# A change to a kernel

A Trainium2 kernel in Tile. Each change is traced through the code before it is run; then its result is given, and at the end why.

## The inputs

From the reference program:

~~~python
D_MODEL = 1024
BATCH = 1
SEQ = 1024
DEPTH = 1
GRID_W = 64
CTX_LEN = 256
LRU_WIDTH = 1280
LRU_BLOCKS = 16
LRU_BLOCK = LRU_WIDTH // LRU_BLOCKS
LRU_CONV = 4
LRU_C = 8.0
RWKV_HEAD = 64
RWKV_WIDTH = 1024
RWKV_HEADS = RWKV_WIDTH // RWKV_HEAD
LORA_W = 64
LORA_A = 64
LORA_G = 160
RWKV_IN = 3 * RWKV_WIDTH + 2 * LORA_W + 2 * LORA_A + LORA_G
N_IN = 2 * LRU_WIDTH + RWKV_IN + 2 * D_MODEL
D_FF = ((8 * D_MODEL // 3 + 255) // 256) * 256
RMS_EPS = 1e-6
GN_EPS = 64e-5
L2_EPS = 1e-12
kernel_name = 'hybrid_rglru_rwkv7_prefix_block'
~~~

The reference program's inputs, by name, type and shape:

~~~text
x: float32 [1, 1024, 1024]
c: float32 [1, 1024]
ctx: float32 [1, 256, 1024]
c_ctx: float32 [1024]
norm_mix_g: float32 [1, 1024]
norm_ffn_g: float32 [1, 1024]
w_mod: float32 [1, 1024, 6144]
b_mod: float32 [1, 6144]
w_in: float32 [1, 1024, 8096]
lru_conv_w: float32 [1, 2, 4, 1280]
lru_conv_b: float32 [1, 2, 1280]
lru_wa: float32 [1, 2, 16, 80, 80]
lru_ba: float32 [1, 2, 1280]
lru_wx: float32 [1, 2, 16, 80, 80]
lru_bx: float32 [1, 2, 1280]
lru_lambda: float32 [1, 2, 1280]
w_o_lru: float32 [1, 1280, 1024]
rwkv_mu: float32 [1, 2, 3488]
rwkv_w0: float32 [1, 2, 1024]
rwkv_w2: float32 [1, 2, 64, 1024]
rwkv_a0: float32 [1, 2, 1024]
rwkv_a2: float32 [1, 2, 64, 1024]
rwkv_g2: float32 [1, 160, 1024]
rwkv_k_k: float32 [1, 1024]
rwkv_k_a: float32 [1, 1024]
rwkv_r_k: float32 [1, 16, 64]
rwkv_ln_g: float32 [1, 1024]
rwkv_ln_b: float32 [1, 1024]
w_o_rwkv: float32 [1, 1024, 1024]
w_out: float32 [1, 1024, 1024]
w_ffn_in: float32 [1, 1024, 5632]
w_ffn_out: float32 [1, 2816, 1024]
norm_final_g: float32 [1024]
~~~

## The kernel

This version passes the check below. Parts that the changes do not touch are left out, as marked.

~~~python
import math
from contextlib import ExitStack
import concourse.bass as bass
import concourse.tile as tile
from concourse import mybir
from concourse._compat import with_exitstack
F32 = mybir.dt.float32
F32R = mybir.dt.float32r
AF = mybir.ActivationFunctionType
ALU = mybir.AluOpType
AX = mybir.AxisListType
PSUM = bass.MemoryType.PSUM
DRAM = bass.MemoryType.DRAM
P = 128
D = 1024
KD = D // P
SEQ = 1024
CTX = 256
T = SEQ + CTX
GRID_W = 64
ROWS = SEQ // GRID_W
LRU = 1280
LBLK = 16
LB = 80
NH = 16
NU = 2 * NH
NSTEP = T // 32
DFF = 2816
KF = DFF // P
# ... lines 30 to 32 left out
RMS_EPS = 1e-6
GN_EPS = 64e-5
L2_EPS = 1e-12
LAT = ((0, 512), (512, 512))
CTXS = ((SEQ, CTX),)
SEGS = LAT + CTXS
UX0, UY0, R0, K0, V0, WD0, AD0, GD0, GL0, GR0 = 0, 10, 20, 28, 36, 44, 45, 46, 47, 55
NOSYNC = mybir.DependencyInfo(mybir.DependencyClass.NoSync, mybir.DependencyReason.DATA)
class Ctx:
    act_last = None
    nheld = 0
    def act(self, *a, **b):
        ins = self.nc.scalar.activation(*a, **b).ins
        if self.act_last is not None:
            self.tc.add_manual_dep(ins, self.act_last, NOSYNC, reason="table order")
        self.act_last = ins.name
def bcast(ap, axis, n):
    a = ap.unsqueeze(axis)
    shape = list(a.shape)
    shape[axis] = n
    return a.to_broadcast(shape)
def split(nc, hi, lo, src, eng=None):
    nc.scalar.copy(hi, src)
    (eng or nc.vector).tensor_tensor(lo, src, hi.bitcast(F32), ALU.subtract)
def split2(nc, hi, lo, src, eng=None):
    nc.vector.tensor_copy(hi, src)
    (eng or nc.vector).tensor_tensor(lo, src, hi.bitcast(F32), ALU.subtract)
def load_split(k, src, n, tag, eng=None):
    nc = k.nc
    raw = k.wpool.tile([P, n], F32, name="wraw_" + tag, tag="wraw", bufs=k.wbufs[0])
    k.wlast = nc.sync.dma_start(raw, src).ins.name
    hi = k.wpool.tile([P, n], F32R, name="whi_" + tag, tag="whi", bufs=k.wbufs[1])
    lo = k.wpool.tile([P, n], F32R, name="wlo_" + tag, tag="wlo", bufs=k.wbufs[1])
    split(nc, hi, lo, raw, eng)
    return hi, lo
def mm3(nc, out, wh, wl, xh, xl, first, last):
    nc.tensor.matmul(out, wh, xh, start=first, stop=False)
    nc.tensor.matmul(out, wh, xl, start=False, stop=False)
    nc.tensor.matmul(out, wl, xh, start=False, stop=last)
def rstd_all(k, pool, psum, src, n, tag, bufs=2):
    nc = k.nc
    sq = pool.tile([P, KD, n], F32, name="sq_" + tag, tag="sq", bufs=bufs)
# ... lines 75 to 77 left out
    ss = psum.tile([P, 512], F32, name="ss_" + tag, tag="ss", bufs=k.ssbufs)
    nc.tensor.matmul(ss[:, 0:n], k.ones, sq[:, 0], start=True, stop=True)
    rt = pool.tile([P, n], F32, name="rt_" + tag, tag="rt", bufs=2)
    nc.scalar.activation(rt, ss[:, 0:n], AF.Sqrt, bias=k.eps_rms, scale=1.0 / D)
    rs = pool.tile([P, n], F32, name="rs_" + tag, tag="rstd", bufs=5)
    nc.vector.reciprocal(rs, rt)
    return rs
def modulated(k, pool, src, rs, n, gs, sh, hi, lo, tag, aside=()):
    nc = k.nc
    for kk in range(KD):
        t = pool(kk) if callable(pool) else pool.tile([P, n], F32, name=f"mt_{tag}_{kk}", tag="mt", bufs=4)
        if kk in aside:
            nc.scalar.activation(t, src[:, kk], AF.Identity, scale=gs[:, kk:kk + 1])
            nc.gpsimd.tensor_tensor(t, t, rs, ALU.mult)
        else:
            nc.vector.scalar_tensor_tensor(t, src[:, kk], gs[:, kk:kk + 1], rs, ALU.mult, ALU.mult)
        nc.scalar.activation(hi[:, kk], t, AF.Identity, bias=sh[:, kk:kk + 1])
        nc.vector.scalar_tensor_tensor(lo[:, kk], t, sh[:, kk:kk + 1], hi[:, kk].bitcast(F32), ALU.add, ALU.subtract)
def in_order(k, dma):
    if k.dma_last is not None:
        k.tc.add_manual_dep(dma.ins, k.dma_last, NOSYNC, reason="order")
    k.dma_last = dma.ins.name
def adaln_pe(k, pool, psum, t, cs):
    nc = k.nc
    wm = pool.tile([P, 2, D], F32, name=f"wm{t}", tag="wm", bufs=2)
    in_order(k, nc.sync.dma_start(wm, k.A["w_mod"][t:t + 2].rearrange("t p f -> p t f")))
    ps = psum.tile([P, 2, 2], F32, name=f"psmod{t}", tag="psmod", bufs=2)
    for i in range(2):
        for kk in range(KD):
            nc.tensor.matmul(ps[:, i], wm[:, i, kk * P:(kk + 1) * P], k.csil[:, kk], start=(kk == 0), stop=(kk == KD - 1))
    nc.vector.tensor_tensor(k.modv[:, t:t + 2], ps, bcast(k.bmod[:, t:t + 2], 2, 2), ALU.add)
def adaln_dve(k, pool, csb, t, cs, n=2):
    nc = k.nc
    wm = pool.tile([P, n, D], F32, name=f"wmt{t}", tag="wmt", bufs=2 if n > 1 else 1)
    in_order(k, nc.sync.dma_start(wm, k.A["w_modT"][t - 8:t - 8 + n].rearrange("t p f -> p t f")))
    for i in range(n):
        for c in cs:
            scr = wm[:, i]
            if c < len(cs) - 1:
                scr = pool.tile([P, D], F32, name=f"scr{t}_{i}_{c}", tag="scr", bufs=1)
            nc.vector.scalar_tensor_tensor(scr, wm[:, i], 1.0, csb[:, c], ALU.mult, ALU.mult, accum_out=k.modv[:, t + i, c:c + 1])
    for c in cs:
        nc.vector.tensor_tensor(k.modv[:, t:t + n, c], k.modv[:, t:t + n, c], k.bmod[:, t:t + n], ALU.add)
def silu_rows(k, pool, n):
    csb = pool.tile([P, n, D], F32, name="csb")
    k.nc.sync.dma_start(csb, bcast(k.A["c_rows"][0:n], 0, P))
    k.nc.scalar.activation(csb, csb, AF.Silu)
    return csb
def small(k, name, shape, pool=None):
    t = (pool or k.cpool).tile(shape, F32, name="c_" + name)
    k.nc.sync.dma_start(t, k.A[name])
    return t
def phase0(k):
# ... lines 131 to 137 left out
    k.ones = k.cpool.tile([P, P], F32, name="ones")
    nc.gpsimd.memset(k.ones, 1.0)
    k.eps_rms = k.cpool.tile([P, 1], F32, name="eps_rms")
    nc.gpsimd.memset(k.eps_rms, RMS_EPS)
    k.eps_gn = k.cpool.tile([P, 1], F32, name="eps_gn")
    nc.gpsimd.memset(k.eps_gn, GN_EPS)
    k.csil = k.cpool.tile([P, KD, 2], F32, name="csil")
    nc.scalar.activation(k.csil, cc, AF.Silu)
    k.modv = k.cpool.tile([P, 48, 2], F32, name="modv")
ASIDE = (3, 6)
P0ORDER = "x0 w0 x1 w1 w2 w3 x2 x3 x4".split()
def phase0_h(k):
    nc, A = k.nc, k.A
    with k.tc.tile_pool(name="p0", bufs=1) as pool, k.tc.tile_pool(name="ps0", bufs=1, space=PSUM) as ps:
# ... lines 152 to 154 left out
        for what in P0ORDER:
# ... lines 156 to 159 left out
            else:
                xs[s] = pool.tile([P, KD, 256], F32, name=f"xt{s}")
                in_order(k, nc.sync.dma_start(xs[s], A["ctxT"] if s == 4 else A["xT"][:, :, s * 256:(s + 1) * 256]))
                rs[s] = rstd_all(k, pool, ps, xs[s], 256, f"x{s}", 1)
        gs = k.cpool.tile([P, 2, KD], F32, name="gs_mix")
        sh = k.cpool.tile([P, 2, KD], F32, name="sh_mix")
# ... lines 166 to 171 left out
def inproj(k, m, ps, segs, mt=P, src=None):
    nc = k.nc
    src = k.A["w_in"][m] if src is None else src
    outs = [(ps.tile([P, 512], F32, name=f"pin{m}_{c}", tag="in", bufs=k.inbufs)[0:mt, 0:w], c, w) for c, w in segs]
    for f in range(2):
        n = KD // 2 * mt
        raw = k.wpool.tile([P, n], F32, name=f"wraw{m}_{f}", tag="wraw", bufs=2)
        nc.sync.dma_start(raw, src[:, f * n:(f + 1) * n])
        hi = k.wpool.tile([P, n], F32R, name=f"whi{m}_{f}", tag="whi", bufs=2)
        lo = k.wpool.tile([P, n], F32R, name=f"wlo{m}_{f}", tag="wlo", bufs=2)
# ... lines 182 to 193 left out
def phase_ux(k):
    nc = k.nc
    k.inbufs = 3
    with k.tc.tile_pool(name="pux", bufs=1) as pool, k.tc.tile_pool(name="psux", bufs=2, space=PSUM) as ps, \
            k.tc.tile_pool(name="pl1", bufs=1) as k.lpool1, k.tc.tile_pool(name="plru", bufs=4) as lp:
# ... lines 199 to 203 left out
        for m in range(10):
            outs = inproj(k, UX0 + m, k.psin, SEGS)
            u = pool.tile([P, T], F32, name=f"ux{m}", tag="ux")
            ul = u[:, 0:SEQ].rearrange("p (r c) -> p r c", c=GRID_W)
            for q in range(2):
                nc.scalar.copy(ul[:, :, 32 * q:32 * q + 32], outs[q][0].rearrange("p (c r) -> p r c", r=ROWS))
            nc.scalar.copy(u[:, SEQ:T], outs[2][0])
            nc.sync.dma_start(k.ux_d[m * P:(m + 1) * P, :], u)
            while done < LYIELD * (m * P // (2 * LT)) - 4:
# ... lines 213 to 216 left out
        for q in range(n):
# ... lines 218 to 221 left out
            for j in range(KD * q // n, KD * (q + 1) // n):
                outs = inproj(k, V0 + j, k.psin, SEGS)
                with k.tc.high_priority(offset=1500):
                    zv = pool.tile([P, T], F32, name=f"zv{j}", tag="ux")
                    shift(k, zv, held(k, outs, VEV), V0 + j - R0)
                v_rows(k, pool, ps, zv, j)
        for _ in bg:
# ... lines 229 to 231 left out
NFILL = 15
VEV = 2
INLO = 1
POFF = 400
def plain(k, start=0):
    jobs = [(UY0 + i, k.uy_d, i) for i in range(10)]
    jobs += [(GL0 + i, k.gl_d, i) for i in range(8)] + [(GR0 + i, k.gr_d, i) for i in range(8)]
    for m, dst, i in jobs[start:]:
        for o, c, w in inproj(k, m, k.psin, LAT):
            u = k.evp.tile([P, 512], F32, name=f"ev{m}_{c}", tag="ev", bufs=EVB)
            k.nc.scalar.copy(u, o)
            k.nc.sync.dma_start(dst[i * P:(i + 1) * P, c:c + w], u)
        yield
def prio_next(k, g, off):
    with k.tc.high_priority(offset=off):
        next(g, None)
def lru_consts(k):
# ... lines 249 to 256 left out
    w = k.lpool0.tile([LT, 5] + n[1:], F32, name="lt", tag="lt", bufs=1)
# ... lines 258 to 270 left out
    k.cpos = k.lpool1.tile(n, F32, name="cpos")
    nc.vector.scalar_tensor_tensor(k.cpos, p, 2.0, ab, ALU.mult, ALU.add)
    nc.vector.tensor_scalar(k.cpos, k.cpos, 8.0, None, ALU.mult)
    k.cneg = k.lpool1.tile(n, F32, name="cneg")
    nc.vector.tensor_scalar(k.cneg, k.cpos, -1.0, None, ALU.mult)
LT = 120
NT = 11
LQ = (CTXS[0], LAT[0], LAT[1])
LORD = ((0, 1, 2), (0, 2, 1))
LYIELD = 24
LRB = dict(lup=5, lxc=4, lg0=5, lg1=4, la=10, lh=4, ll=4, lst=4, gw=3, gwr=1, lho=1)
def lru_tiles(k, pool, ps):
    nc, act = k.nc, k.act
    def tile_(nm, tag, shape=(LT, 512), dt=F32):
        return pool.tile(list(shape), dt, name=nm, tag=tag, bufs=LRB[tag])
    rows = lambda t: min(LT, LRU - t * LT)
    def weights(t, d):
        gw = tile_(f"gw{t}_{d}", "gw", (LT, 3, 2 * LT), F32R)
        r = slice(0, rows(t))
        raw = tile_(f"gwr{t}_{d}", "gwr", (LT, 2, 2 * LT))
        nc.sync.dma_start(raw, k.A["lru_w"][t, d])
        nc.scalar.copy(gw[r, 0], raw[r, 0])
        nc.vector.tensor_tensor(gw[r, 1], raw[r, 0], gw[r, 0].bitcast(F32), ALU.subtract)
        if rows(t) == LT:
            nc.scalar.activation(gw[:, 2], raw[:, 1], AF.Identity, scale=k.lsel[:, 0:1])
            nc.vector.scalar_tensor_tensor(gw[:, 2], raw[:, 1], k.lsel[:, 1:2], gw[:, 2].bitcast(F32), ALU.mult, ALU.add)
        return gw
    def conv(p, d, q):
# ... lines 299 to 301 left out
        for t in ts(p):
# ... lines 303 to 314 left out
            for j in range(3):
                nc.vector.scalar_tensor_tensor(xc, tap(j), k.lcw[r, t, d, j:j + 1], xc, ALU.mult, ALU.add)
            out.append(xc)
        return out
    def gates(p, d, q, xcs, gws):
        w = LQ[q][1]
        hl = []
        for t, xc in zip(ts(p), xcs):
# ... lines 323 to 325 left out
            nc.vector.tensor_tensor(lo, xc, hi.bitcast(F32), ALU.subtract)
            hl.append((hi, lo))
        out = []
        for i, t in enumerate(ts(p)):
# ... lines 330 to 332 left out
            if rows(t) == LT:
                st = tile_(f"lst{t}_{d}_{q}", "lst", dt=F32R)[:, 0:w]
                c = slice(0, 40) if i == 0 else slice(80, LT)
                for x, y in enumerate((0, 1, 0)):
                    nc.sync.dma_start(st[40 * x:40 * x + 40].bitcast(F32), hl[1 - i][y][c].bitcast(F32))
                passes.append((2, st))
            pg = ps.tile([LT, 2, 512], F32, name=f"pg{t}_{d}_{q}", tag="pg", bufs=2)
            for g in range(2):
                for x, (v, m) in enumerate(passes):
                    nc.tensor.matmul(pg[r, g, 0:w], gw[r, v, g * LT:g * LT + rows(t)], m, start=(x == 0), stop=(x == len(passes) - 1))
            z = []
            for g, b in enumerate((k.lba, k.lbx)):
                y = tile_(f"lg{g}{t}_{d}_{q}", f"lg{g}")[r, 0:w]
                act(y, pg[r, g, 0:w], AF.Sigmoid, bias=b[r, t, d:d + 1])
                z.append(y)
            out.append([xcs[i]] + z)
        return out
    def rates(p, d, q, cur):
        w = LQ[q][1]
        for i, t in enumerate(ts(p)):
            r = slice(0, rows(t))
            xc, z, gi = cur[i]
            a = tile_(f"la{t}_{d}_{q}", "la")[r, 0:w]
            nc.gpsimd.tensor_tensor(gi, gi, xc, ALU.mult)
            act(a, z, AF.Exp, scale=k.cneg[r, t, d:d + 1])
            nc.gpsimd.tensor_tensor(xc, a, a, ALU.mult)
            act(z, z, AF.Tanh, scale=k.cpos[r, t, d:d + 1])
            nc.vector.scalar_tensor_tensor(z, xc, 1.0, z, ALU.add, ALU.mult)
            cur[i] = (a, z, gi)
    last, held_h, ho = {}, {}, {}
    def finish(p, d, q, cur):
        for a, s, gi in cur:
            act(s, s, AF.Sqrt)
        for i, t in enumerate(ts(p)):
            a, s, gi = cur[i]
            r, w = slice(0, rows(t)), LQ[q][1]
# ... lines 369 to 385 left out
    gws = None
    for n, u in enumerate(units):
        p, d, q = u
        if q == 0:
# ... lines 390 to 402 left out
KBB = 2
INDVE = 1
# ... lines 405 to 417 left out
def held(k, outs, n):
    out = []
    for i, (p, c, w) in enumerate(outs):
        if i < n:
            t = k.evp.tile([P, 512], F32, name=f"held{k.nheld}", tag="ev", bufs=EVB)[:, 0:w]
            k.nheld += 1
            k.nc.scalar.copy(t, p)
            p = t
        out.append((p, c, w))
    return out
def mu_consts(k):
    nc = k.nc
    k.mu = small(k, "mu", [P, 27, 2], k.hpool)
    k.mu2 = small(k, "mu2", [LORA_G2, 2], k.hpool)
    for n, mu, sh in (("cmu", k.mu, [P, 27]), ("cmu2", k.mu2, [LORA_G2, 1])):
        c = k.hpool.tile(sh, F32, name=n)
        flat = mu if len(mu.shape) == 3 else bcast(mu, 1, 1)
        nc.vector.tensor_reduce(c, flat, AX.X, ALU.add)
        nc.vector.tensor_scalar(c, c, -1.0, 1.0, ALU.mult, ALU.add)
        setattr(k, n, c)
def a2_consts(k):
    nc = k.nc
    k.blk2 = small(k, "blk2", [P, 2], k.c2pool)
    k.rkblk = small(k, "rkblk", [P, KD, 2], k.c2pool)
    k.kk_k = small(k, "rwkv_k_k", [P, KD], k.c2pool)
    k.ka = small(k, "rwkv_k_a", [P, KD], k.c2pool)
    k.ka1 = k.c2pool.tile([P, KD], F32, name="ka1")
    nc.vector.tensor_scalar(k.ka1, k.ka, -1.0, 1.0, ALU.mult, ALU.add)
    k.w0 = small(k, "rwkv_w0", [P, 2, KD], k.c2pool)
    k.a0 = small(k, "rwkv_a0", [P, 2, KD], k.c2pool)
def kk_norm(k, pool, ps, zk, u, parts):
    nc = k.nc
    ss = ps.tile([P, 8, 2], F32, name=f"kss{u}", tag="aux")
    for o, n, j in parts:
        sq = k.prep.tile([P, 512], F32, name=f"ksq{u}_{o}", tag="ksq", bufs=2)
        nc.scalar.activation(sq[:, 0:n], zk[:, o:o + n], AF.Square, scale=k.kk_k[:, j:j + 1])
        for t in range(n // P):
            nc.tensor.matmul(ss[:, o // P + t], sq[:, t * P:(t + 1) * P], k.blk2, start=True, stop=True)
    rt = k.prep.tile([P, 8, 2], F32, name=f"krt{u}", tag="krt", bufs=1)
    nc.scalar.activation(rt, ss, AF.Sqrt)
    nc.vector.tensor_scalar(rt, rt, L2_EPS, None, ALU.max)
    rr = k.prep.tile([P, 8, 2], F32, name=f"krr{u}", tag="krr", bufs=1)
    nc.vector.reciprocal(rr, rt)
    kk = pool.tile([P, SEQ], F32, name=f"kk{u}", tag="kk", bufs=2)
    for o, n, j in parts:
        rx = k.prep.tile([P, 4, 2, 64], F32, name=f"krx{u}_{o}", tag="ksq", bufs=2)
        nc.scalar.copy(rx[:, 0:n // P], bcast(rr[:, o // P:o // P + n // P], 3, 64))
        pb = ps.tile([P, 512], F32, name=f"kpb{u}_{o}", tag="aux")
        for t in range(n // P):
            nc.tensor.transpose(pb[:, t * P:(t + 1) * P], rx[:, t].rearrange("p a b -> p (a b)"), k.ident)
        nc.vector.scalar_tensor_tensor(kk[:, o:o + n], zk[:, o:o + n], k.kk_k[:, j:j + 1], pb[:, 0:n], ALU.mult, ALU.mult)
    return kk
def v_rows(k, pool, ps, zv, j):
    nc = k.nc
    for o, n in SEGS:
        nt = n // P
        vt = pool.tile([P, 4, P], F32, name=f"vt{j}_{o}", tag="vt")
        pv = ps.tile([P, 4, P], F32, name=f"pv{j}_{o}", tag="aux", bufs=1)
        for t in range(nt):
            nc.tensor.transpose(pv[:, t], zv[:, o + t * P:o + (t + 1) * P], k.ident)
        nc.scalar.copy(vt[:, 0:nt], pv[:, 0:nt])
        nc.sync.dma_start(k.v_d.rearrange("(t p) c -> p t c", p=P)[:, o // P:o // P + nt, j * P:(j + 1) * P], vt[:, 0:nt])
def step_of(d, c):
    lat = SEQ // 32
    c = c + 8 if c < lat else c - lat
    return c if d == 0 else (7 - c if c < 8 else 47 - c)
def steps(ap, d, c, n, by=1, base=0):
    a = step_of(d, c) - base
    return ap[a::(by if d == 0 else -by)][0:n]
def wkv_operands(k, pool, ps, u, zr, zk, kk, ws, bc):
    nc = k.nc
    n = 256
    def place(i):
        return (4 * u + i, SEQ) if u < 2 else (u - 2, i * n)
    def gates(i):
# ... lines 493 to 496 left out
        for d in range(2):
            G = k.gpad[d][k.gturn % 2]
            lo_, hi_ = (0, 64) if d == 0 else (1, 65)
            pz = ps.tile([P, 2, n], F32, name=f"pz{j}_{o}_{d}", tag="pz", bufs=1)
            for g in range(2):
                for w in (wh, wl):
                    nc.tensor.matmul(pz[:, g], w[:, g, d], k.lora[g][d][:, sl], start=(w is wh), stop=(w is wl))
            k.act(G[:, :, lo_:hi_], pz[:, 0].rearrange("p (a b) -> p a b", b=64), AF.Sigmoid, bias=k.w0[:, d, j:j + 1])
            a = pool.tile([P, n], F32, name=f"av{j}_{o}_{d}", tag="av", bufs=4)
# ... lines 506 to 509 left out
            else:
                nc.vector.tensor_tensor_scan(f, k.reset[:, 0:260], f, 0.0, ALU.mult, ALU.add)
            Gs.append(G)
            as_.append(a)
        k.gturn += 1
        return Gs, as_
    def operands(i, Gs, as_):
# ... lines 517 to 521 left out
        tl = lambda nm, d, b=4: pool.tile([P, n], F32, name=f"{nm}{j}_{o}_{d}", tag=nm, bufs=b)
        kds, kms = [], []
        def store(t, dst, d):
            for c in range(2):
                u0 = d * NH + 2 * j
                nc.sync.dma_start(steps(dst, d, o // 32 + c, 4, 2, base)[:, :, u0:u0 + 2].rearrange("e r h i -> r e (h i)"),
                                  t[64 * c:64 * c + 64])
        for d in range(2):
# ... lines 530 to 533 left out
            em = pool.tile([P, 4, 65], F32, name=f"em{j}_{o}_{d}", tag="em", bufs=4)
# ... lines 535 to 538 left out
            (nc.gpsimd if 0 in POOLOPS else nc.vector).tensor_tensor(kd, kd, zk[:, sl], ALU.mult)
            kds.append(kd)
            kb = pool.tile([P, 4, 2, 2, 32], F32, name=f"kb{j}_{o}_{d}", tag="kb", bufs=KBB)
            kr = pool.tile([P, 4, 2, 2, 32], F32, name=f"kr{j}_{o}_{d}", tag="kr", bufs=3)
            c16 = lambda t: t.rearrange("p (a b) -> p a b", b=32)
            o16 = lambda t, x: t[:, :, :, x].rearrange("p e c s -> p (e c) s")
            (nc.gpsimd if 2 in POOLOPS else nc.vector).tensor_tensor(o16(kb, 0), c16(kd), c16(ep), ALU.mult)
            nc.vector.scalar_tensor_tensor(a, kk[:, sl], -1.0, a, ALU.mult, ALU.mult)
            (nc.gpsimd if 1 in POOLOPS else nc.vector).tensor_tensor(o16(kb, 1), c16(a), c16(ep), ALU.mult)
            s3 = lambda t: t.rearrange("p (e c s) -> p e c s", c=2, s=32)
            e3 = lambda w: em[:, :, w].rearrange("p e (c s) -> p e c s", s=32)
            nc.gpsimd.tensor_tensor(kr[:, :, :, 1], s3(kk[:, sl]), e3(inc), ALU.mult)
            if lat:
                nc.gpsimd.tensor_tensor(kr[:, :, :, 0], s3(zr[:, sl]), e3(ex), ALU.mult)
            else:
                nc.gpsimd.memset(kr[:, :, :, 0], 0.0)
            for h in range(2):
                nc.sync.dma_start(steps(k.skb_d[not lat][:, 0:64], d, o // 32, 8, 1, base)[:, :, d * NH + 2 * j + h].rearrange("s p f -> p s f"),
                                  kr[64 * h:64 * h + 64].rearrange("p e c x s -> p (e c) (x s)"))
            kt = pool.tile([P, 4, P], F32, name=f"kt{j}_{o}_{d}", tag="kt", bufs=2)
            pt = ps.tile([P, 4, P], F32, name=f"pkt{j}_{o}_{d}", tag="aux")
            for e in range(4):
                nc.tensor.transpose(pt[:, e], kb[:, e].rearrange("p c x s -> p (c x s)"), k.ident)
            nc.scalar.copy(kt, pt)
            store(kt, k.ska_d[not lat], d)
            kms.append((kb, kr))
        pm = ps.tile([P, 2, 2, 4, 64], F32, name=f"pm{j}_{o}", tag="pm", bufs=1)
        for d, (kb, kr) in enumerate(kms):
            for e in range(4):
                for c in range(2):
                    for h in range(2):
                        r = slice(64 * h, 64 * h + 64)
                        nc.tensor.matmul(pm[64 * c:64 * c + 64, h, d, e], kb[r, e, c].rearrange("p x s -> p (x s)"),
                                         kr[r, e, c].rearrange("p x s -> p (x s)"), start=True, stop=True)
            for c in range(2):
                g = slice(64 * d + 32 * c, 64 * d + 32 * c + 32)
                nc.scalar.copy(bc[g, :, 4 * i:4 * i + 4].rearrange("s t e h -> s h e t"), pm[64 * c + 32:64 * c + 64, :, d, :, 32:64])
            km = pool.tile([P, 4, 2, 64], F32, name=f"km{j}_{o}_{d}", tag="km", bufs=2)
            nc.vector.tensor_tensor(km, pm[:, :, d].rearrange("p h e i -> p e h i"), bcast(bcast(k.msk[:, d], 1, 2), 1, 4), ALU.mult)
            store(km.rearrange("p e h i -> p e (h i)"), k.skb_d[not lat][:, 64:P], d)
        if lat:
            nc.gpsimd.tensor_tensor(kds[0], kds[0], kds[1], ALU.add)
            nc.gpsimd.tensor_tensor(kds[0], kds[0], zr[:, sl], ALU.mult)
            pbn = ps.tile([P, 2, 2], F32, name=f"pbn{j}_{o}", tag="aux")
            for t in range(2):
                nc.tensor.matmul(pbn[:, t], kds[0][:, t * P:(t + 1) * P], k.rkblk[:, j], start=True, stop=True)
            nc.vector.tensor_copy(k.bonus[:, o // P:o // P + 2, j], pbn)
    for grp in ((0, 1), (2, 3)):
# ... lines 587 to 590 left out
def wkv_inverse(k, pool, bcs):
    nc = k.nc
    n, u0 = len(bcs), bcs[0][0]
    bpt = pool.tile([P, n, 32, 32], F32, name=f"bp{u0}", tag="bp", bufs=BPB)
    for i, (u, bc) in enumerate(bcs):
        nc.vector.transpose(bpt[0:64, i], bc[0:64])
        nc.vector.transpose(bpt[64:P, i, :, ::-1], bc[64:P, ::-1, :])
    X = pool.tile([P, n, 32, 32], F32, name=f"X{u0}", tag="X", bufs=XB)
    nc.gpsimd.memset(X, 0.0)
    nc.gpsimd.memset(X.rearrange("p n a b -> p n (a b)")[:, :, ::33], 1.0)
    yield
    for t in range(31):
        m = 31 - t
        tmp = pool.tile([P, 512], F32, name=f"it{u0}_{t}", tag="itmp", bufs=1)
# ... lines 605 to 610 left out
    xos = pool.tile([P, n, 32, 32], F32, name=f"xo{u0}", tag="bp", bufs=BPB)
    for i, (u, _) in enumerate(bcs):
        ctx = u < 2
        xo = xos[:, i]
# ... lines 615 to 628 left out
def gate(k, pool, pin, ps):
    nc = k.nc
    sub = lambda out, a, b: nc.vector.tensor_tensor(out, a, b.bitcast(F32), ALU.subtract)
    z, z2 = [k.zrp.tile([mt, SEQ], F32, name=f"gd{mt}", tag="zr", bufs=2) for mt in (P, LORA_G2)]
    shift(k, z, held(k, inproj(k, GD0, pin, LAT), GEV), GD0 - R0)
    k.act(z, z, AF.Sigmoid)
    zh, zl = [[pool.tile([P, 512], F32R, name=f"gz{t}{i}", tag=t, bufs=2) for i in range(2)] for t in ("km", "kt")]
# ... lines 636 to 639 left out
    zs = pool.tile([P, SEQ], F32R, name="gzs", tag="bc", bufs=2)
# ... lines 641 to 645 left out
    raw = pool.tile([P, D], F32, name="g2raw", tag="zk", bufs=2)
    nc.sync.dma_start(raw, k.A["rwkv_g2"][0:P])
    gl2, gx2 = [pool.tile([P, 2, 512], F32R, name="g2" + n, tag="kk", bufs=2) for n in "ls"]
    gs = []
    for i in range(2):
        c = slice(i * 512, i * 512 + 512)
        gh, gl, gx = pool.tile([P, 512], F32R, name=f"g2h{i}", tag="kb", bufs=KBB), gl2[:, i], gx2[:, i]
        split2(nc, gh, gl, raw[:, c])
        r2 = k.prep.tile([LORA_G2, 512], F32, name=f"g2r{i}", tag="ksq", bufs=2)
# ... lines 655 to 657 left out
        for x in (1, 3):
            sub(gx[q[x]], r2, gx[q[0]])
        gs.append((gh, gl, gx))
    for t in range(8):
        s = slice(t * P, (t + 1) * P)
        for c, (gh, gl, gx) in enumerate(gs):
            pg = (ps.tile([P, 512], F32, name=f"pgate{t}_{c}", tag="aux") if GAUX else pin.tile([P, 512], F32, name=f"pgate{t}_{c}", tag="in", bufs=k.inbufs))
            for i, (x, g) in enumerate(((zh[t // 4], gh), (zh[t // 4], gl), (zl[t // 4], gh), (zs, gx))):
                nc.tensor.matmul(pg, x[:, s if x is zs else slice(t % 4 * P, t % 4 * P + P)], g, start=(i == 0), stop=(i == 3))
            for h, tag in enumerate(("ep", "em")):
                e = pool.tile([P, 260], F32, name=f"gate{t}_{c}_{h}", tag=tag, bufs=4)[:, 0:256]
                nc.scalar.copy(e, pg[:, h * 256:h * 256 + 256])
                nc.sync.dma_start(k.gate_d[s, c * 512 + h * 256:][:, 0:256], e)
def lora_inputs(k, cp, pool, pin):
    nc = k.nc
    k.lora = []
    for g, m in enumerate((WD0, AD0)):
        outs = inproj(k, m, pin, SEGS)
        x = [cp.tile([P, T], F32R, name=f"lora{g}_{d}") for d in range(2)]
        for o, n, t, w, zp in ((0, SEQ, "zr", SEQ, k.zrp), (SEQ, CTX, "ksq", 512, k.prep)):
            z = zp.tile([P, w], F32, name=f"lz{g}_{o}", tag=t, bufs=2)[:, 0:n]
# ... lines 679 to 682 left out
            for d in range(2):
                a, b = [slice(64 * i, 64 * i + 64) for i in (d, 1 - d)]
                nc.vector.tensor_copy(x[d][a, c], z[a])
                nc.vector.tensor_tensor(x[d][b, c], z[a], x[d][a, c].bitcast(F32), ALU.subtract)
        k.lora.append(x)
def phase_a2(k, hc):
    nc, A, tc = k.nc, k.A, k.tc
    k.inbufs = 3
    NUNIT = 2 + KD
    with tc.tile_pool(name="pprep", bufs=1) as k.prep, tc.tile_pool(name="pzr", bufs=1) as k.zrp, tc.tile_pool(name="pa2c", bufs=1) as cp, \
            tc.tile_pool(name="pa2", bufs=2) as pool, tc.tile_pool(name="psa2", bufs=2, space=PSUM) as ps, \
# ... lines 694 to 697 left out
        k.pdec = cp.tile([P, 2, 20, KD], F32, name="pdec")
        k.reset = cp.tile([P, 261], F32, name="reset")
# ... lines 700 to 702 left out
        for d in range(2):
            g = [cp.tile([P, 4, 65], F32, name=f"gpad{d}_{i}") for i in range(2)]
            for t in g:
                nc.gpsimd.memset(t[:, :, (64 if d == 0 else 0):][:, :, 0:1], 0.0)
            k.gpad.append(g)
        k.msk = cp.tile([P, 2, 64], F32, name="msk")
        nc.sync.dma_start(k.msk, A["wkv_mask"])
        lora_inputs(k, cp, pool, pin)
        gate(k, pool, pin, ps)
        invs, ws, held_bc = [], {}, []
        def turn(n):
            with tc.high_priority(offset=INVP if k.unit >= INVU else 0):
                for _ in range(n):
                    while invs and next(invs[0], 0) == 0:
                        invs.pop(0)
        def weights(j):
            if j not in ws:
                raw = k.wpool.tile([P, 512], F32, name=f"lwr{j}_{len(ws)}", tag="wraw", bufs=2)
                nc.sync.dma_start(raw, A["lora_w"][j])
                w = [pool.tile([P, 2, 2, P], F32R, name=f"lw{x}{j}", tag="lw" + x, bufs=2) for x in "hl"]
                split2(nc, *[t.rearrange("p g d c -> p (g d c)") for t in w], raw)
                ws.clear()
                ws[j] = w
            return ws[j]
        def prepare(u):
            zk = pool.tile([P, SEQ], F32, name=f"zk{u}", tag="zk", bufs=2)
            if u < 2:
                parts = [(i * CTX, CTX, 4 * u + i) for i in range(4)]
                for o, _, j in parts:
                    shift(k, zk, held(k, inproj(k, K0 + j, pin, CTXS), CEV), K0 + j - R0, SEQ - o)
                return None, zk, kk_norm(k, pool, ps, zk, u, parts)
            j = u - 2
            shift(k, zk, held(k, inproj(k, K0 + j, pin, LAT), KEV), K0 + j - R0)
            zr = k.zrp.tile([P, SEQ], F32, name=f"zr{u}", tag="zr", bufs=2)
            shift(k, zr, held(k, inproj(k, R0 + j, pin, LAT), REV), j)
            return zr, zk, kk_norm(k, pool, ps, zk, u, [(o, n, j) for o, n in LAT])
        fill = plain(k, NFILL)
        nd = FILLA
        for _ in range(FILLA):
            next(fill)
        def due(x):
            for (a, b), (c, d) in zip(FPTS, FPTS[1:]):
                if x <= c:
                    return (b + (d - b) * (x - a) / (c - a)) * (26 - NFILL)
            return 26 - NFILL
        nxt = prepare(0)
        for u in range(NUNIT):
            cur, k.unit = nxt, u
            bc = pool.tile([P, 32, 16, 2], F32, name=f"bc{u}", tag="bc", bufs=2)
            for i, _ in enumerate(wkv_operands(k, pool, ps, u, *cur, weights, bc)):
                if i == 0 and u + 1 < NUNIT:
                    nxt = prepare(u + 1)
                    if u == 0:
                        hc.close()
                        ip = right.enter_context(tc.tile_pool(name="pinv", bufs=1, side="right"))
                turn(1 if u + 1 < NUNIT else LASTN)
                while nd < due(4 * u + i + 1):
                    next(fill, None)
                    nd += 1
            held_bc.append((u, bc.rearrange("p t a b -> p t (a b)")))
            if any(u == r[-1] for r in ROUNDS):
                turn(100)
                invs.append(wkv_inverse(k, ip, held_bc))
                held_bc = []
                turn(1)
# ... lines 768 to 772 left out
INVO = 0
LQ0 = ()
BPB = 1
XB = 1
INVP = 0
INVU = 9
FILLA = 0
ROUNDS = ((0, 1), (2, 3), (4, 5), (6, 7), (8,), (9,))
FPTS = ((0, 0), (38, 1), (40, 1))
NEND = 3
SETV = 0
PACE = 1
MORE = (1, 2, 3)
NRD = 3
XPACE = 1
GNI = 1
GAUX = 1
EVB = 2
NRING = 3
ORDER = ([8, 9] + list(range(8)), [9, 8] + list(range(7, -1, -1)))
def wkv_setup(k):
    nc, bp = k.nc, k.bp
    z = lambda n, sh: bp.tile(sh, F32, name=n)
    k.ska = [z(f"ska{i}", [P, NU, 64]) for i in range(NRING)]
    k.skb = [z(f"skb{i}", [P, NU, 64]) for i in range(NRING)]
    for i, t in enumerate(k.ska):
        nc.scalar.copy(t[0:64], bcast(k.ident[0:64, 0:64], 1, NU))
    k.tvu = [[z(f"tvu{a}_{i}", [P, 2, 8, 64]) for i in range(3)] for a in range(2)]
    k.pb = z("pb", [P, 2, 20, KD])
# ... lines 802 to 806 left out
def chunk(s, d):
    return ORDER[d][s // 4], (s % 4 if d == 0 else 3 - s % 4)
def pair(ap, i0, i1):
    return ap[i0:i1 + 1:i1 - i0] if i1 > i0 else ap[i0::i1 - i0][0:2]
def chunk_id(s, d):
    b, c = chunk(s, d)
    return 4 * b + c
def new_tvu(k, s, a):
    nc = k.nc
    src = pair(k.v_d.rearrange("(c s) f -> c s f", s=32), chunk_id(s, 0), chunk_id(s, 1))
    t = k.tvu[a][s % 3]
    nc.sync.dma_start(t[64:96].rearrange("p d h i -> p d (h i)"), src[:, :, a * 512:a * 512 + 512].rearrange("d s f -> s d f"))
    return t
def wkv_load(k, s):
    nc = k.nc
    ska, skb = k.ska[s % NRING], k.skb[s % NRING]
    if s % 4 == 0:
        xc = k.bpool.tile([P, 4, 2, 4, 32], F32, name=f"xc{s}", tag="xc", bufs=2)
        nc.sync.dma_start(xc.rearrange("p n a v t -> p (n a v t)"), (k.x_d[:, s - 8:s - 4] if s >= 8 else k.xc_d[:, s:s + 4]).rearrange("p s f -> p (s f)"))
        k.xc[s // 4] = xc
    lat, c = s >= 8, s - 8 if s >= 8 else s
    for t, src in ((skb, k.skb_d), (ska[64:P], k.ska_d)):
        nc.sync.dma_start(t.rearrange("p u f -> p (u f)"), src[not lat][c].rearrange("r u f -> r (u f)"))
def wkv_chain(k, a):
    nc, pool, ps = k.nc, k.bpool, k.psb
    def mm(*a, **b):
        k.pe_last = nc.tensor.matmul(*a, **b, start=True, stop=True).ins.name
    def copy(out, src):
        (nc.vector.tensor_copy if k.turn % 5 in COPYD else nc.scalar.copy)(out, src)
        k.turn += 1
    unit = lambda d, i: d * NH + a * 8 + i
    units = [(v, g, slice(32 * g, 32 * g + 32), g // 2, (g % 2) * 4 + v) for v in range(4) for g in range(4)]
    def outputs(s, tvu):
        if s < 8:
            return
        skb = k.skb[s % NRING]
        py = k.psb2.tile([P, 4, 64], F32, name=f"py{s}_{a}", tag="py", bufs=1)
        for v, g, gr, d, i in units:
            mm(py[gr, v], skb[:, unit(d, i), 0:32], tvu[:, d, i])
        ys = k.op.tile([P, 256], F32, name=f"ys{s}_{a}", tag="ys", bufs=4)
        copy(ys, py.rearrange("p v i -> p (v i)"))
        for d in range(2):
            nc.sync.dma_start(k.y_d[d, chunk_id(s, d), 2 * a:2 * a + 2].rearrange("h t f -> (h t) f"), ys[64 * d:64 * d + 64])
# ... lines 850 to 852 left out
    for s in range(NSTEP):
# ... lines 854 to 859 left out
        t = ps.tile([P, 2, 4, 64], F32, name=f"ru{s}_{a}", tag="ru", bufs=2)
# ... lines 861 to 863 left out
        r = pool.tile([P, 4, 64], F32, name=f"rs{s}_{a}", tag="rs", bufs=2)
        copy(r, t[:, 0])
        yield
        if a == 0:
# ... lines 868 to 873 left out
        for g in range(4):
            copy(tvu[96:P, g // 2, g % 2 * 4:g % 2 * 4 + 4], t[32 * g:32 * g + 32, 1])
        yield
        if nxt is not None:
            pn = (k.psb2 if a and s >= 8 else ps).tile([P, 8, 64], F32, name=f"pn{s}_{a}", tag="pn", bufs=1)
# ... lines 879 to 881 left out
            for d in range(2):
                h = slice(64 * d, 64 * d + 64)
                nt = nxt[0:64, d]
                if s % 2 == 0:
                    copy(nt, pn[h])
                else:
                    b1, c1 = chunk(s + 1, d)
                    pv = k.pb[h, :, b1 * 2 + c1 // 2, a * 4:a * 4 + 4].rearrange("p h j -> p j h")
                    nc.vector.tensor_tensor(nt.rearrange("p (j h) i -> p j h i", h=2), pn[h].rearrange("p (j h) i -> p j h i", h=2), bcast(pv, 3, 64), ALU.mult)
        yield
        if a == 1:
# ... lines 893 to 897 left out
def lru_out(k, pool, ps):
    nc, A = k.nc, k.A
    for q in range(2):
        sl = slice(q * 512, q * 512 + 512)
        hs = []
        for i in range(10):
            r = slice(i * P, (i + 1) * P)
            h = pool.tile([P, 512], F32, name=f"lh{q}_{i}", tag="lh", bufs=2)
            u = pool.tile([P, 512], F32, name=f"lu{q}_{i}", tag="lu", bufs=2)
# ... lines 907 to 911 left out
            hi = pool.tile([P, 512], F32R, name=f"lhi{q}_{i}", tag="lhi", bufs=10)
            lo = pool.tile([P, 512], F32R, name=f"llo{q}_{i}", tag="llo", bufs=10)
            split(nc, hi, lo, h, nc.vector if on_dve else nc.gpsimd)
            hs.append((hi, lo))
        for o in range(KD):
            raw = pool.tile([P, 10 * P], F32, name=f"olr{q}_{o}", tag="olr", bufs=1)
            nc.sync.dma_start(raw, A["w_o_lru"][o])
            whi = pool.tile([P, 10 * P], F32R, name=f"olh{q}_{o}", tag="olh", bufs=2)
            wlo = pool.tile([P, 10 * P], F32R, name=f"oll{q}_{o}", tag="oll", bufs=2)
            for c in (slice(0, 5 * P), slice(5 * P, 10 * P)):
                split(nc, whi[:, c], wlo[:, c], raw[:, c], nc.gpsimd)
            g = pool.tile([P, 512], F32, name=f"olg{q}_{o}", tag="olg", bufs=2)
            nc.sync.dma_start(g, k.gl_d[o * P:(o + 1) * P, sl])
            k.act(g, g, AF.Sigmoid)
            p = ps.tile([P, 512], F32, name=f"pol{q}_{o}", tag="fl", bufs=2)
            for i in range(10):
                c = slice(i * P, (i + 1) * P)
                hi, lo = hs[i]
                for x, (w, h) in enumerate(((whi, hi), (whi, lo), (wlo, hi))):
                    ins = nc.tensor.matmul(p, w[:, c], h, start=(i + x == 0), stop=(i == 9 and x == 2)).ins
                    if k.pe_after is not None:
                        k.tc.add_manual_dep(ins, k.pe_after, NOSYNC, reason="pace")
# ... lines 934 to 938 left out
LASTN = 2
CTXP = 8
CTXO = 1500
SETO = 1000
TAIL = 45
FILLAT = (3, 7)
COPYD = (1, 3)
CTXW = 1
KEV = 0
REV = 0
CEV = 0
GEV = 2
LEV = 2
GNY = 1
GNS = (28, 32, 36)
NFEND = 40
POOLOPS = (0, 1)
def phase_b(k):
    tc = k.tc
    k.gnp = k.root.enter_context(tc.tile_pool(name="gnp", bufs=1, side="right"))
    with tc.tile_pool(name="bp", bufs=1) as k.bp, tc.tile_pool(name="olp", bufs=1) as op, \
            tc.tile_pool(name="psc1", bufs=1, space=PSUM) as k.psb, tc.tile_pool(name="psc2", bufs=1, space=PSUM) as k.psb2, \
            tc.tile_pool(name="pso", bufs=1, space=PSUM) as pso:
# ... lines 962 to 966 left out
        for _ in range(FILL0):
# ... lines 968 to 997 left out
        for _ in back:
# ... lines 999 to 1004 left out
def adaln_rest(k):
    nc, A = k.nc, k.A
    csb = k.gnp.tile([P, D], F32, name="csb1", tag="rows", bufs=2)
    nc.sync.dma_start(csb, bcast(A["c_rows"][0], 0, P))
    nc.scalar.activation(csb, csb, AF.Silu)
    for t in range(16, 48):
        wm = k.gnp.tile([P, D], F32, name=f"wmr{t}", tag="big", bufs=GBUFS)
        ins = nc.sync.dma_start(wm, A["w_modT"][t - 8]).ins
        pace(k, ins)
        nc.vector.scalar_tensor_tensor(wm, wm, 1.0, csb, ALU.mult, ALU.mult, accum_out=k.modv[:, t, 0:1])
        nc.vector.tensor_tensor(k.modv[:, t, 0:1], k.modv[:, t, 0:1], k.bmod[:, t:t + 1], ALU.add)
        yield
HALVES = ((2, 3, 4, 5), (0, 1, 6, 7))
HSEGS = (((256, 0, 512),), ((0, 0, 256), (768, 256, 256)))
def half_load(k, half, dst, src, paced=False):
    for t, c, w in HSEGS[half]:
        ins = k.nc.sync.dma_start(dst[..., c:c + w], src[..., t:t + w]).ins
        if paced:
            pace(k, ins)
def pace(k, ins):
    k.tc.add_manual_dep(ins, k.wlast, NOSYNC, reason="pace")
def norms(k, pool, ps):
    k.lng, k.lnb = [pool.tile([P, D], F32, name="c_" + n, tag="rows", bufs=2) for n in ("lng", "lnb")]
    k.nc.sync.dma_start(k.lng, k.A["rwkv_ln_g"])
    k.nc.sync.dma_start(k.lnb, k.A["rwkv_ln_b"])
    for tb, last in ((3, GNS[0] - 1), (4, GNS[0] - 1), (2, GNS[1] - 1), (5, GNS[1] - 1), (1, 35), (6, 35)):
        while k.step < last:
            yield
        yield from group_norm(k, pool, ps, tb)
GBUFS = 7
def group_norm(k, pool, ps, tb, out=None):
# ... lines 1036 to 1039 left out
    big = lambda nm: pool.tile([P, NH, 64], F32, name=f"{nm}{tb}", tag="big", bufs=GBUFS)
    sm = lambda nm: pool.tile([P, NH], F32, name=f"{nm}{tb}", tag=nm, bufs=1)
    flat = lambda t: t.rearrange("p a i -> p (a i)")
    y, v, g = big("gy"), big("gv"), big("gg")
    y1 = k.c1p.tile([P, NH, 64], F32, name="gy1_7") if tb == 7 else big("gy1")
# ... lines 1045 to 1051 left out
        for _ in range(GNY):
# ... lines 1053 to 1081 left out
    for q in range(2):
# ... lines 1083 to 1087 left out
        pt = ps.tile([P, 4, P], F32, name=f"prw{tb}_{q}", tag="gn", bufs=k.gnbufs)
# ... lines 1089 to 1095 left out
def proj(k, ps, name, w, nk, xs, n=512):
    nc = k.nc
    p = ps.tile([P, 512], F32, name=name, tag="mm", bufs=5)
    for kk in range(nk):
        c = slice(kk * P, (kk + 1) * P)
        mm3(nc, p[:, 0:n], w[0][:, c], w[1][:, c], xs[0](kk), xs[1](kk), kk == 0, kk == nk - 1)
    return p
def pieces(k, nm, tag, bufs):
    pool = k.hap if tag == "ha" else k.xp
    return [pool.tile([P, KD, 512], F32R, name=nm + x, tag=tag, bufs=bufs) for x in ("hi", "lo")]
def rwkv_weight(k, half, o):
    return load_split(k, k.A["w_o_rwkv"][o], D, f"or{half}_{o}", k.nc.gpsimd)
def rwkv_out(k, half, rhl, mhl, back, ready):
    nc, pool = k.nc, k.c1p
    for o in range(KD):
        w = ready.pop(0) if ready else rwkv_weight(k, half, o)
        rows = slice(o * P, (o + 1) * P)
        g = pool.tile([P, 512], F32, name=f"gr{half}_{o}", tag="gg", bufs=2)
        t = pool.tile([P, 512], F32, name=f"gt{half}_{o}", tag="gt", bufs=2)
# ... lines 1115 to 1122 left out
def mix_out(k, half, mhl, back):
    for o in range(KD):
        w = load_split(k, k.A["w_out"][o], D, f"wo{half}_{o}", k.nc.gpsimd)
        p = proj(k, k.ps, f"pwo{half}_{o}", w, KD, (lambda i: mhl[0][:, i], lambda i: mhl[1][:, i]))
        x = k.x1[:, o, half * 512:half * 512 + 512]
        k.nc.vector.scalar_tensor_tensor(x, p, k.modv[:, 16 + o, 0:1], x, ALU.mult, ALU.add)
        back(o)
def phase_c1(k):
    nc, A, tc = k.nc, k.A, k.tc
    r0 = pieces(k, "r0", "ha", 2)
    k.x1 = k.xp.tile([P, KD, SEQ], F32, name="x1")
    r1 = pieces(k, "r1", "hb", 4)
    gens = [group_norm(k, k.gnp, k.ps2, tb, r1) for tb in (0, 7)]
    def advance(n):
        for _ in range(n):
            while gens and next(gens[0], 0) == 0:
                gens.pop(0)
    with tc.tile_pool(name="c1p", bufs=1) as k.c1p:
# ... lines 1141 to 1149 left out
        def first(o):
            advance(8 + GNY)
            if o == 2:
                for x in range(2):
                    nc.sync.dma_start(r1[x][:, :, P:3 * P].bitcast(F32), k.rw_d[1, x, :, :, P:3 * P])
        def more(n, half):
            def go(o):
                if o % 2 == 1:
                    half_load(k, half, k.x1[:, o - 1:o + 1, half * 512:half * 512 + 512], A["xT"][:, o - 1:o + 1], XPACE)
                for _ in range(n):
                    next(mod, None)
            return go
# ... lines 1162 to 1167 left out
    k.gs = nrm.tile([P, KD], F32, name="gs_ffn")
    nc.vector.tensor_scalar(k.gs, k.modv[:, 32:40, 0], 1.0, None, ALU.add)
    nc.vector.tensor_tensor(k.gs, k.gs, k.gffn, ALU.mult)
    k.sh = nrm.tile([P, KD], F32, name="sh_ffn")
# ... lines 1172 to 1175 left out
def modt(k, box, kk, tag):
    if kk % 4 == 0:
        box[0] = k.gnp.tile([P, 4, 256], F32, name=f"mt_{tag}_{kk}", tag="big", bufs=GBUFS)
    return box[0][:, kk % 4]
def rstd_x1(k, sl, tag):
    nc = k.nc
    ss = k.ps2.tile([P, 512], F32, name="ss_" + tag, tag="ss", bufs=2)
    for q in range(2):
        sq = k.gnp.tile([P, 4, 256], F32, name=f"sq_{tag}_{q}", tag="big", bufs=GBUFS)
        nc.scalar.activation(sq, k.x1[:, 4 * q:4 * q + 4, sl], AF.Square)
        for i in range(4):
            nc.tensor.matmul(ss[:, 0:256], k.ones, sq[:, i], start=(q + i == 0), stop=(q == 1 and i == 3))
    return rstd(k, ss[:, 0:256], tag)
def rstd(k, ss, tag):
    rt = k.gnp.tile([P, 256], F32, name="rt_" + tag, tag="rt", bufs=1)
    k.nc.scalar.activation(rt, ss, AF.Sqrt, bias=k.eps_rms, scale=1.0 / D)
    rs = k.gnp.tile([P, 256], F32, name="rs_" + tag, tag="rstd", bufs=2)
    k.nc.vector.reciprocal(rs, rt)
    return rs
def ffn_norm(k, half):
    h = pieces(k, f"h{half}", "hb", 4)
    for s in range(2):
        sl, ho = slice(half * 512 + s * 256, half * 512 + s * 256 + 256), slice(s * 256, s * 256 + 256)
        rs = rstd_x1(k, sl, f"f{half}_{s}")
        mt = lambda kk, box=[None]: modt(k, box, kk, f"f{half}_{s}")
        modulated(k, mt, k.x1[:, :, sl], rs, 256, k.gs, k.sh, h[0][:, :, ho], h[1][:, :, ho], f"f{half}_{s}")
    return h
NQ = 2
OUTQ = 2
OUTP = ()
LASTC = ((0, 256), (256, 256), (512, 256), (768, 256))
FIRST = [(i, q) for q in range(2) for i in range(NQ)] + [(i, q) for i in range(NQ, 4) for q in range(2)]
FGROUPS = ((0, 4), (4, 4), (8, 4), (12, 4), (16, 3), (19, 3))
def phase_c2(k):
    nc, A, tc = k.nc, k.A, k.tc
    with tc.tile_pool(name="pc2f", bufs=2) as pool:
        def up(f, i, ws, q, ah, al):
            xs = (lambda j: k.h[q][0][:, j], lambda j: k.h[q][1][:, j])
            pg, pu = [proj(k, k.ps, f"pf{n}{f}_{q}", w, KD, xs) for n, w in zip("gu", ws)]
            a = pool.tile([P, 512], F32, name=f"sil{f}_{q}", tag="sil")
            nc.scalar.activation(a, pg, AF.Silu)
            nc.vector.tensor_tensor(a, a, pu, ALU.mult)
            split(nc, ah[:, 2 * i + q], al[:, 2 * i + q], a)
        def down(o, c, n, w, nf, ah, al, f0):
            q, b = c // 512, slice(c % 512, c % 512 + n)
            p = proj(k, k.ps, f"pfo{f0}_{o}_{c}", w, nf, (lambda j: ah[:, 2 * j + q, b], lambda j: al[:, 2 * j + q, b]), n)
            x = k.x1[:, o, c:c + n]
            nc.vector.scalar_tensor_tensor(x, p[:, 0:n], k.modv[:, 40 + o, 0:1], x, ALU.mult, ALU.add)
        win = lambda f, x: [load_split(k, A["w_ffn_in"][t], D, f"fi{t}" + x) for t in (f, KF + f)]
        for f0, nf in FGROUPS:
# ... lines 1226 to 1239 left out
            else:
                wh, wl = pieces(k, "fol", "hb", 4)
                for o in range(KD):
                    raw = k.wpool.tile([P, nf * P], F32, name=f"wraw_l{o}", tag="wraw", bufs=k.wbufs[0])
                    nc.sync.dma_start(raw, A["w_ffn_out"][o][:, f0 * P:])
                    split(nc, wh[:, o, 0:nf * P], wl[:, o, 0:nf * P], raw)
                for c, n in LASTC:
                    ss = k.ps2.tile([P, 512], F32, name=f"ss_o{c}", tag="ss", bufs=2)
                    for o in range(KD):
                        down(o, c, n, (wh[:, o], wl[:, o]), nf, ah, al, f0)
                        x = k.x1[:, o, c:c + n]
                        sq = k.gnp.tile([P, 512], F32, name=f"sq_o{c}_{o}", tag="big", bufs=GBUFS)
# ... lines 1252 to 1255 left out
def phase_out(k, c0, n, ss):
    nc = k.nc
    for c in range(c0, c0 + n, 256):
        rs = rstd(k, ss[:, c - c0:c - c0 + 256], f"o{c}")
        t0 = (256, 512, 0, 768)[c // 256]
        for q in range(OUTQ):
            m = KD // OUTQ
            xn = k.gnp.tile([P, 4, 256], F32, name=f"xo{c}_{q}", tag="big", bufs=GBUFS)[:, 0:m]
            (nc.gpsimd if q in OUTP else nc.vector).tensor_tensor(xn, k.x1[:, m * q:m * q + m, c:c + 256], bcast(rs, 1, m), ALU.mult)
            nc.sync.dma_start(k.out.rearrange("(k p) t -> p k t", p=P)[:, m * q:m * q + m, t0:t0 + 256], xn)
def scratch(k):
    d = k.dpool
    t = lambda n, s: d.tile(s, F32, name=n)
# ... lines 1269 to 1284 left out
def tile_hybrid_block(ctx: ExitStack, tc: tile.TileContext, A, out, stop=None, dump=None):
    k = Ctx()
    k.tc, k.nc, k.A, k.out = tc, tc.nc, A, out
    pool = lambda *a, **b: ctx.enter_context(tc.tile_pool(*a, **b))
# ... lines 1289 to 1291 left out
    def end(name, **arrs):
        if dump is not None and stop == name:
            for n, a in ((n, arrs[n]) for n in dump):
                k.nc.sync.dma_start(dump[n], a)
        return stop == name
    k.ssbufs = 2
    phase0(k)
    with ExitStack() as ha, ExitStack() as hc:
        k.hpool = hp = ha.enter_context(tc.tile_pool(name="hpool", bufs=1))
        cp = hc.enter_context(tc.tile_pool(name="hcp", bufs=1, side="right"))
        k.h = [[p.tile([P, KD, n], F32R, name=f"h{n}{x}") for x in ("hi", "lo")] for p, n in ((hp, SEQ), (cp, CTX))]
        k.wpool = ha.enter_context(tc.tile_pool(name="wpool", bufs=2))
        k.psin = ha.enter_context(tc.tile_pool(name="psin", bufs=1, space=PSUM))
# ... lines 1305 to 1307 left out
        k.evp = ha.enter_context(tc.tile_pool(name="evp", bufs=1))
# ... lines 1309 to 1311 left out
        k.bonus = k.cpool.tile([P, 8, 8, 2], F32, name="bonus")
# ... lines 1313 to 1324 left out
    k.ps = pool(name="psc", bufs=1, space=PSUM)
# ... lines 1326 to 1331 left out
def unlayout(r):
    import numpy as np
    return np.ascontiguousarray(np.asarray(r).T.reshape(GRID_W, ROWS, D).transpose(1, 0, 2).reshape(1, SEQ, D))
# ... lines 1335 to 1339 left out
    def ktiles(a):
        return ca(a.reshape(-1, P, a.shape[1]).transpose(1, 0, 2))
    def wtiles(w):
        kin, n = w.shape
        return ca(w.reshape(kin // P, P, n // P, P).transpose(2, 1, 0, 3).reshape(n // P, P, kin))
    def cols(v):
        return ca(v.reshape(-1, P).T)
# ... lines 1347 to 1361 left out
    def ltile(v):
        v = np.pad(v, [(0, 0)] * (v.ndim - 1) + [(0, NT * LT - LRU)]).reshape(v.shape[:-1] + (NT, LT))
        return ca(np.moveaxis(v, (-1, -2, 0), (0, 1, 2)))
# ... lines 1365 to 1417 left out
_INS = ['x', 'c', 'ctx', 'c_ctx', 'norm_mix_g', 'norm_ffn_g', 'w_mod', 'b_mod', 'w_in', 'lru_conv_w', 'lru_conv_b',
# ... lines 1419 to 1421 left out
def kernel(**inputs):
# ... lines 1423 to 1429 left out
    for name, a in layout({n: inputs[n] for n in _INS}).items():
        a = _np.ascontiguousarray(a)
        arrays[f"in_{name}_dram"] = a
        args[name] = nc.dram_tensor(f"in_{name}_dram", a.shape, _mybir.dt.from_np(a.dtype), kind="ExternalInput").ap()
    out = nc.dram_tensor("out_0_dram", (D, SEQ), F32, kind="ExternalOutput").ap()
# ... lines 1435 to 1439 left out
~~~

## The check

Each version is built for the chip and then run in the instruction-level simulator with its race detector on. The run must end, and the outputs must be finite and agree with the reference within bounds. A version can fail by a data race, a semaphore race, a deadlock, NaN or inf, wrong values, a read of memory that it has not written, or a refusal by the build. The simulator fills memory that was never written with NaN and refuses most reads of bytes that still belong to an earlier tile. Tile gives a tile its slot at its first write; tiles of one tag take their slots in the order in which the code first writes them, while other ready work may be reordered; a deadlock over slots is found when the kernel is built.

## Change 1, to the kernel above

~~~diff
--- before.py
+++ after.py
@@ -562,19 +562,19 @@
             nc.scalar.copy(kt, pt)
             store(kt, k.ska_d[not lat], d)
             kms.append((kb, kr))
-        pm = ps.tile([P, 2, 2, 4, 64], F32, name=f"pm{j}_{o}", tag="pm", bufs=1)
         for d, (kb, kr) in enumerate(kms):
+            pm = ps.tile([P, 2, 4, 64], F32, name=f"pm{j}_{o}_{d}", tag="pm", bufs=2)
             for e in range(4):
                 for c in range(2):
                     for h in range(2):
                         r = slice(64 * h, 64 * h + 64)
-                        nc.tensor.matmul(pm[64 * c:64 * c + 64, h, d, e], kb[r, e, c].rearrange("p x s -> p (x s)"),
+                        nc.tensor.matmul(pm[64 * c:64 * c + 64, h, e], kb[r, e, c].rearrange("p x s -> p (x s)"),
                                          kr[r, e, c].rearrange("p x s -> p (x s)"), start=True, stop=True)
             for c in range(2):
                 g = slice(64 * d + 32 * c, 64 * d + 32 * c + 32)
-                nc.scalar.copy(bc[g, :, 4 * i:4 * i + 4].rearrange("s t e h -> s h e t"), pm[64 * c + 32:64 * c + 64, :, d, :, 32:64])
+                nc.scalar.copy(bc[g, :, 4 * i:4 * i + 4].rearrange("s t e h -> s h e t"), pm[64 * c + 32:64 * c + 64, :, :, 32:64])
             km = pool.tile([P, 4, 2, 64], F32, name=f"km{j}_{o}_{d}", tag="km", bufs=2)
-            nc.vector.tensor_tensor(km, pm[:, :, d].rearrange("p h e i -> p e h i"), bcast(bcast(k.msk[:, d], 1, 2), 1, 4), ALU.mult)
+            nc.vector.tensor_tensor(km, pm.rearrange("p h e i -> p e h i"), bcast(bcast(k.msk[:, d], 1, 2), 1, 4), ALU.mult)
             store(km.rearrange("p e h i -> p e (h i)"), k.skb_d[not lat][:, 64:P], d)
         if lat:
             nc.gpsimd.tensor_tensor(kds[0], kds[0], kds[1], ALU.add)
~~~

### Trace

1. The diff is confined to `operands` inside `wkv_operands`.
   - Allocation: `pm` moves from one tile per call, `[P, 2, 2, 4, 64]` with `bufs=1`, into the `d` loop as `[P, 2, 4, 64]` with `bufs=2`, tag "pm", name `pm{j}_{o}_{d}`.
   - Matmul output: `pm[64c.., h, d, e]` becomes `pm[64c.., h, e]`.
   - Scalar copy: its source loses the `d` index.
   - Mask multiply: its source is `pm.rearrange("p h e i -> p e h i")` in place of `pm[:, :, d]`.

2. PSUM space. The old tile is 2·2·4·64 = 1024 fp32 = 4096 B, two banks, one slot: two banks. The new tile is 2·4·64 = 512 fp32 = 2048 B, one bank, two slots: two banks. With "in" at 3, "aux" at 2 and "pz" at 1 (256·2 fp32 = 2048 B), the printed tags come to 8 banks before and after. The total is unchanged.

3. Slots and names. `place` gives j = 4u+i, o = SEQ for u < 2, and j = u-2, o = 256i after that, so adding `_{d}` keeps every name distinct. For i = 0, d = 0 takes slot 0 and d = 1 slot 1; the next call's d = 0 needs slot 0, whose readers are two scalar copies and one vector multiply. Those depend on matmuls, the mask, `bc` and "km" slots, and the store DMAs of `km` follow. No cycle arises, and `kms` still holds both directions' `kb` (KBB = 2) and `kr` (3) as before.

4. Shapes of the readers. The copy source `pm[64c+32:64c+64, :, :, 32:64]` is [32, 2, 4, 32] as s, h, e, t; the destination rearranged to "s h e t" agrees. The multiply reads [128, 4, 2, 64] against a `km` of the same shape, with the mask broadcast to it. Only one input is in PSUM. All 128 partitions are covered: c = 0 writes 0..63 and c = 1 writes 64..127, for each h and e. No byte is read unwritten.

5. Accumulation flags. Each matmul has `start=True, stop=True`, so clearing a bank's bits does not disturb finished data; nothing accumulates afterwards. Putting h = 0 and h = 1 in one zero region is harmless for the written-bits.

6. Where do the matmuls sit in the array? The operands are `kb[r, e, c]` and `kr[r, e, c]` with `r = slice(64 * h, 64 * h + 64)`. Contraction is over 64 partitions starting at 0 for h = 0 and 64 for h = 1: two different row tiles. The output starts at 64c, so the column tile is the same for both h.

7. Banks in the old layout. One h step was 2·4·64 = 512 fp32 = 2048 B, exactly one bank. All row-tile-0 matmuls wrote the first bank and all row-tile-64 matmuls the second, whatever d, e and c. The sequence e = 0, c = 0, h = 0 then h = 1 therefore went to separate banks.

8. Banks in the new layout. One h step is 4·64 = 256 fp32 = 1024 B, half a bank. First trips, d = 0, e = 0, c = 0: h = 0 writes partitions 0..63, bytes 0..255 of the bank; h = 1 writes partitions 0..63, bytes 1024..1279 of the same bank. A middle trip, e = 2, c = 1: bytes 512..767 and 1536..1791 on partitions 64..127. The last, e = 3, c = 1: bytes 768..1023 and 1792..2047. Every h pair uses one bank and the same two quadrants.

9. Does something order the pair? They are adjacent on TensorE, with no instruction between, and disjoint columns mean no data dependency. The Trainium skill's page on PSUM states that different row tiles cannot access the same bank at the same time, that software must synchronise them, and that such writes of one tiling mode into one bank and quadrant raise a collision error at 4 or more fp32 columns per matmul. Its tensor-engine page says matmuls in distinct row groups run concurrently, with starts about 4 ns apart, so program order is not enough. Tile leaves two TensorE instructions to queue order only, and gives exactly row tiles in one bank as the exception. Each write is 64 columns wide, far longer than the start gap, so they overlap.

10. Could c or e separate them? The inner loop is h, so the two row tiles are always neighbours; (c = 0, h = 1) to (c = 1, h = 0) differ in quadrants, but the pair inside each c does not. The slot change by d does not part h either.

11. Left-out lines of `operands` make the inputs and cannot alter the bank of `pm`. Space, slots, shapes and flags close; the unordered writes of two row tiles into one bank remain, met at the first `pm` of the first unit on every schedule. The forecast is a PSUM bank conflict.

Verdict before the run: it fails with a data race (chance of passing: 6 in 100).

### Result

The version failed with a data race.

~~~text
PsumBankConflict: PSUM bank conflict (core 0): PE WRITE(pm0_1024_0_7061) and the earlier PE WRITE(pm0_1024_0_7061) both use PSUM bank 6, partitions 0-31, and nothing orders them: the earlier instruction is PE instruction #3141 and engine PE is only synchronized with PE instructions through #3117. PSUM collision: two Tensor Engine matmuls from different row tiles (stationary operands at SBUF partitions 0 and 64, tiling mode 64x64) write the same PSUM bank quadrant (partitions 0-63 and 0-63) without ordering. The PE array runs different row tiles of one tiling mode concurrently; on trn2 this is NRT error 1004 (PSUM_COLLISION) at 4 or more fp32 columns per matmul and silently wrong sums at 1-2 columns.
Prior Instruction I-7062 :  PE Matmult wait:S[Pool_49]>=300 out=[dt.float32@pm0_1024_0_7061_set:[[512, 64], [1, 64]]] in=[dt.float32@kr0_1024_0_7018_set:[[512, 64], [1, 64]], dt.float32@kb0_1024_0_7017_set:[[512, 64], [1, 64]]] start_tensor_calc=True stop_tensor_calc=True tile_size=(64, 64) tile_position=(0, 0) 
Current Instruction I-7063 :  PE Matmult out=[dt.float32@pm0_1024_0_7061_set+256:[[512, 64], [1, 64]]] in=[dt.float32@kr0_1024_0_7018_set+32768:[[512, 64], [1, 64]], dt.float32@kb0_1024_0_7017_set+32768:[[512, 64], [1, 64]]] start_tensor_calc=True stop_tensor_calc=True tile_size=(64, 64) tile_position=(64, 0) 
~~~

## Trying a fix

Steps 8 and 9 found it: I-7062, `tile_position=(0, 0)`, and I-7063, `(64, 0)` at `+256`, are the h = 0 and h = 1 writes into bank 6. The repair needs a separate bank per h, within the two `pm` banks.

~~~diff
--- before.py
+++ after.py
@@ -564,16 +564,18 @@
             kms.append((kb, kr))
         for d, (kb, kr) in enumerate(kms):
-            pm = ps.tile([P, 2, 4, 64], F32, name=f"pm{j}_{o}_{d}", tag="pm", bufs=2)
+            pm = [ps.tile([P, 4, 64], F32, name=f"pm{j}_{o}_{d}_{h}", tag="pm", bufs=2) for h in range(2)]
             for e in range(4):
                 for c in range(2):
                     for h in range(2):
                         r = slice(64 * h, 64 * h + 64)
-                        nc.tensor.matmul(pm[64 * c:64 * c + 64, h, e], kb[r, e, c].rearrange("p x s -> p (x s)"),
+                        nc.tensor.matmul(pm[h][64 * c:64 * c + 64, e], kb[r, e, c].rearrange("p x s -> p (x s)"),
                                          kr[r, e, c].rearrange("p x s -> p (x s)"), start=True, stop=True)
             for c in range(2):
                 g = slice(64 * d + 32 * c, 64 * d + 32 * c + 32)
-                nc.scalar.copy(bc[g, :, 4 * i:4 * i + 4].rearrange("s t e h -> s h e t"), pm[64 * c + 32:64 * c + 64, :, :, 32:64])
+                for h in range(2):
+                    nc.scalar.copy(bc[g, :, 4 * i:4 * i + 4, h].rearrange("s t e -> s e t"), pm[h][64 * c + 32:64 * c + 64, :, 32:64])
             km = pool.tile([P, 4, 2, 64], F32, name=f"km{j}_{o}_{d}", tag="km", bufs=2)
-            nc.vector.tensor_tensor(km, pm.rearrange("p h e i -> p e h i"), bcast(bcast(k.msk[:, d], 1, 2), 1, 4), ALU.mult)
+            for h in range(2):
+                nc.vector.tensor_tensor(km[:, :, h], pm[h], bcast(k.msk[:, d], 1, 4), ALU.mult)
             store(km.rearrange("p e h i -> p e (h i)"), k.skb_d[not lat][:, 64:P], d)
         if lat:
~~~

Each h now has its own `pm` tile, padded to one bank, so the two row tiles of a pair never share one. Two slots keep PSUM at 8 banks, and tiles stay per direction. The next direction reuses a slot only after its copies and multiply, which waited for the matmuls. The risk is the split readers: four copies and two multiplies per direction, whose [32, 4, 32] and [128, 4, 64] shapes agree. No slot cycle appears. Chance of passing: 90 in 100.

The patched version passed the check.

The run confirms that one tile per `h` removes the unordered pair and still builds; the patched version was not run on a chip. It cures the fault, since the row tiles no longer share a bank. "needs a separate bank per h" is too strong: an ordering between the two matmuls would also do. It gives up the spare slot: one direction now fills both, so the next waits for its readers. No other printed place shows the slip.

## Why change 1 failed

The rule is on the Trainium skill's PSUM page: different row tiles of one tiling mode may not write one bank and quadrant at the same time, and software has to order them. Queue order on TensorE does not count as that order. In the original kernel a step of `h` spanned a whole bank, which kept the row tiles apart.

A chip would meet this fault: the message and the page both give error 1004 at 4 or more columns, and these matmuls write 64. No chip run is shown.

The trace in hindsight. Steps 8 and 9 decided it, and the message confirms them; its first tile `pm0_1024_0` is the one that step 11 placed first. The failing result says nothing on slots, space or shapes beyond the version having built. The patched version ran to the end with the same two slots, one bank each, now divided by `h`. The left-out lines of `operands` did not matter.

To carry over. When a PSUM tile is reshaped or split, recompute the byte step of the index that also selects the contraction partitions: matmuls of one tiling mode whose stationary operands start at different row tiles and which write the same quadrants need different banks, or an ordering between them.
